# A change to a kernel

A Trainium2 kernel in Tile for eight cores. Each change is traced through the code before it is run; then its result is given, and at the end why.

## The inputs

From the reference program:

~~~python
D_MODEL = 2048
BATCH = 1
SEQ = 256
DEPTH = 2
HEAD_DIM = 128
N_Q_HEADS = 8
N_KV_HEADS = 2
GQA_GROUP = N_Q_HEADS // N_KV_HEADS
N_MEM_HEADS = 4
MEM_TOKENS = 256
SGU_GROUPS = 4
SGU_CHUNK = 128
Q_BLOCK = 128
GRID_W = 64
ROPE_THETA = 10000.0
N_BRANCH = 3
EPS = 1e-6
D_FF = -(-8 * D_MODEL // (3 * 256)) * 256
SGU_WIDTH = SGU_GROUPS * HEAD_DIM
Q_WIDTH = N_Q_HEADS * HEAD_DIM
KV_WIDTH = N_KV_HEADS * HEAD_DIM
MEM_WIDTH = N_MEM_HEADS * HEAD_DIM
GATE_WIDTH = N_BRANCH * D_MODEL
IN_WIDTH = 2 * SGU_WIDTH + Q_WIDTH + 2 * KV_WIDTH + MEM_WIDTH + GATE_WIDTH
SPLIT_IDX = [2 * SGU_WIDTH,
             2 * SGU_WIDTH + Q_WIDTH,
             2 * SGU_WIDTH + Q_WIDTH + KV_WIDTH,
             2 * SGU_WIDTH + Q_WIDTH + 2 * KV_WIDTH,
             2 * SGU_WIDTH + Q_WIDTH + 2 * KV_WIDTH + MEM_WIDTH]
kernel_name = "hybrid_gated_sgu_gqa_memxattn_encoder"
_drawn_inputs = setup_float32
def setup_float32(seed: int = 0) -> dict:
    key = jax.random.key(0)
    ks = jax.random.split(key, 24)
    f32 = jnp.float32
    def nrm(k, shape, fan_in):
        return jax.random.normal(k, shape, f32) * (fan_in ** -0.5)
    def gain(k, shape):
        return 1.0 + 0.05 * jax.random.normal(k, shape, f32)
    L = DEPTH
    return {
        "x": jax.random.normal(ks[0], (BATCH, SEQ, D_MODEL), f32),
        "mem": jax.random.normal(ks[1], (BATCH, MEM_TOKENS, D_MODEL), f32),
        "norm_mix": gain(ks[2], (L, D_MODEL)),
        "w_in": nrm(ks[3], (L, D_MODEL, IN_WIDTH), D_MODEL),
        "gate_b": 0.01 * jax.random.normal(ks[4], (L, N_BRANCH, D_MODEL), f32),
        "sgu_norm": gain(ks[5], (L, HEAD_DIM)),
        "sgu_w": nrm(ks[6], (L, SGU_GROUPS, SGU_CHUNK, SGU_CHUNK), SGU_CHUNK),
        "sgu_b": 1.0 + 0.05 * jax.random.normal(ks[7], (L, SGU_GROUPS, SGU_CHUNK), f32),
        "q_norm": gain(ks[8], (L, HEAD_DIM)),
        "k_norm": gain(ks[9], (L, HEAD_DIM)),
        "mem_norm": gain(ks[10], (L, D_MODEL)),
        "w_mem_kv": nrm(ks[11], (L, D_MODEL, 2 * MEM_WIDTH), D_MODEL),
        "mq_norm": gain(ks[12], (L, HEAD_DIM)),
        "mk_norm": gain(ks[13], (L, HEAD_DIM)),
        "w_br_sgu": nrm(ks[14], (L, SGU_WIDTH, D_MODEL), SGU_WIDTH),
        "w_br_attn": nrm(ks[15], (L, Q_WIDTH, D_MODEL), Q_WIDTH),
        "w_br_mem": nrm(ks[16], (L, MEM_WIDTH, D_MODEL), MEM_WIDTH),
        "w_out": nrm(ks[17], (L, D_MODEL, D_MODEL), D_MODEL),
        "norm_ffn": gain(ks[18], (L, D_MODEL)),
        "w_gate_up": nrm(ks[19], (L, D_MODEL, 2 * D_FF), D_MODEL),
        "w_down": nrm(ks[20], (L, D_FF, D_MODEL), D_FF),
    }
def setup_float32(seed=0):
    import zlib
    import numpy as np
    out = dict(_drawn_inputs(seed))
    spreads = {}
    factors = {'gate_b': 8.0,
     'q_norm': 8.0,
     'k_norm': 8.0,
     'mem_norm': 8.0,
     'mq_norm': 8.0,
     'mk_norm': 8.0}
    for name, (base, spread) in spreads.items():
        noise = np.random.default_rng([zlib.crc32(name.encode()), seed]).standard_normal(out[name].shape)
        drawn = base * np.exp(spread * noise) if base else spread * noise
        out[name] = __import__('jax').numpy.asarray(drawn.astype(out[name].dtype))
    for name, factor in factors.items():
        out[name] = (out[name] * factor).astype(out[name].dtype)
    return out
def setup_inputs():
    return {k: jnp.asarray(v).astype(jnp.bfloat16) for k, v in setup_float32(0).items()}
~~~

## The kernel

This version passes the check below.

~~~python
import numpy as np
import concourse.bass as bass
from concourse import mybir
BF = mybir.dt.bfloat16
F16 = mybir.dt.float16
F32 = mybir.dt.float32
ACT = mybir.ActivationFunctionType
ALU = mybir.AluOpType
AX = mybir.AxisListType
ET = mybir.EngineType
ALL = [list(range(8))]
EPS = 1e-6
D = 2048
FS = 704
def input_shard_spec():
    a = ("core_a", "core_b", "hbm")
    return {
        "gate_b": (None, None, a),
        "norm_ffn": (None, a),
        "w_out": (None, None, a),
        "w_down": (None, a, None),
        "w_br_sgu": (None, None, a),
        "w_br_attn": (None, None, a),
        "w_br_mem": (None, None, a),
    }
def rope_consts():
    half = 64
    inv = 10000.0 ** (-np.arange(0, half, 2, dtype=np.float32) / half)
    t = np.arange(256)
    ar = (t // 64).astype(np.float32)[:, None] * inv[None, :]
    ac = (t % 64).astype(np.float32)[:, None] * inv[None, :]
    c = np.concatenate([np.cos(ar), np.cos(ar), np.cos(ac), np.cos(ac)], 1)
    s = np.concatenate([-np.sin(ar), np.sin(ar), -np.sin(ac), np.sin(ac)], 1)
    o = np.stack([c, s], 0).reshape(2, 2, 128, 128).transpose(2, 0, 1, 3)
    return np.ascontiguousarray(o.astype(np.float32))
def kernel(tc, ins, outs):
    from contextlib import ExitStack
    with ExitStack() as es:
        _body(es, tc, ins, outs)
def _body(es, tc, ins, outs):
    nc = tc.nc
    out = outs[0]
    V, S, P, T, SP = nc.vector, nc.scalar, nc.gpsimd, nc.tensor, nc.sync
    pool = es.enter_context(tc.sbuf_pool(name="sb", bufs=1))
    wp = es.enter_context(tc.sbuf_pool(name="w", bufs=1))
    tp = es.enter_context(tc.sbuf_pool(name="tmp", bufs=2))
    pp = es.enter_context(tc.psum_pool(name="ps", bufs=8))
    def ps(shape, dt=F32):
        return pp.tile(shape, dt, name="ps", tag="ps")
    def sb(shape, dt, name, bufs=None, tag=None):
        kw = {"name": name}
        if tag:
            kw["tag"] = tag
        if bufs:
            kw["bufs"] = bufs
        return tp.tile(shape, dt, **kw)
    xg = pool.tile([128, 2, 8, 256], F16, name="xg")
    x1g = pool.tile([128, 2, 8, 256], F16, name="x1g")
    yg = pool.tile([128, 2, 8, 256], F16, name="yg")
    bg = pool.tile([128, 2, 8, 256], F16, name="bg")
    rb = [pool.tile([128, 8, 256], BF, name=f"rb{b}") for b in range(2)]
    g1 = pool.tile([128, 8, 268], F16, name="g1")
    vss = pool.tile([128, 2, 3], F32, name="vss")
    sg1 = pool.tile([128, 8, 2], F32, name="sg1")
    sg2 = pool.tile([128, 8, 2], F32, name="sg2")
    res = pool.tile([128, 2, 256], F32, name="res")
    ygb = yg[:].bitcast(BF)
    ident = pool.tile([128, 128], BF, name="ident")
    identh = pool.tile([128, 128], F16, name="identh")
    identf = pool.tile([128, 128], F32, name="identf")
    onesf = pool.tile([128, 128], F32, name="onesf")
    onesb = pool.tile([128, 2], BF, name="onesb")
    vecs = pool.tile([52, 128], BF, name="vecs")
    vec0 = pool.tile([16, 128], BF, name="vec0")
    vt = pool.tile([128, 68], F32, name="vt")
    rope = sb([128, 2, 2, 128], F32, "rope", bufs=1, tag="ape")
    shared = [xg[:], x1g[:], yg[:], bg[:], rb[0][:], rb[1][:], g1[:],
              sg1[:], sg2[:]]
    cc = es.enter_context(tc.collective(replica_groups=ALL, shared_outs=shared, sems=32))
    sem_i = [0]
    tick = pool.tile([1, 1], F32, name="tick")
    def bcast(dst, src, pattern, kind="repeat"):
        s = cc.sems[sem_i[0]]
        sem_i[0] += 1
        inc = cc.remote_dma_broadcast_einops(dst, src, remote_sem=s, **{kind: pattern})
        cc.wait_inc(s, inc, acquire=[dst])
    es.enter_context(tc.manual_schedule(engines={ET.PE, ET.SP, ET.DVE, ET.Activation, ET.Pool}))
    wq = []
    free = [True]
    hold = []
    def sync_dep(a, b, why):
        tc.add_manual_dep(a.ins, b.ins.name,
                          mybir.DependencyInfo(mybir.DependencyClass.Sync, mybir.DependencyReason.DATA), reason=why)
    def wdma(dst, src):
        d = SP.dma_start(out=dst, in_=src)
        if len(wq) >= 3 and not free[0]:
            sync_dep(d, wq[-3], "dma window")
        while hold:
            sync_dep(d, hold.pop(), "exchange first")
        wq.append(d)
        return d
    W = {}
    def load_small(l, parts=(0, 1, 2, 3), bs=(0, 1)):
        wi = ins["w_in"][l].rearrange("(r b p) n -> p b r n", b=2, p=128)
        if ("s", l) not in W:
            W["s", l] = [wp.tile([128, 8, 384], BF, name=f"ws{b}") for b in range(2)]
        sl = ((0, 0, 64), (64, 512, 64), (128, 2048, 128), (256, 1024, 128))
        for b in bs:
            for o, c0, n in [sl[i] for i in parts]:
                wdma(W["s", l][b][:, :, o:o + n], wi[:, b, :, bass.ds(pid * n + c0, n)])
    def load_mem(l):
        wm = ins["w_mem_kv"][l].rearrange("(k p) n -> p k n", p=128)
        t = W["m", l] = wp.tile([128, 16, 256], BF, name="wm")
        wdma(t[:, :, 0:128], wm[:, :, bass.ds((pid // 2) * 128, 128)])
        wdma(t[:, :, 128:192], wm[:, :, bass.ds(pid * 64 + 512, 64)])
    def load_gates(l, pieces=range(6)):
        wi = ins["w_in"][l].rearrange("(r b p) n -> p b r n", b=2, p=128)
        for i in pieces:
            b, br = i // 3, i % 3
            if True:
                t = wp.tile([128, 8, 256], BF, name="wg", tag="wbig", bufs=8)
                wdma(t[:], wi[:, b, :, bass.ds(pid * 256 + 3072 + br * 2048, 256)])
                W["g", l, b, br] = t
    def load_br(l, parts=(0, 1)):
        if 0 in parts:
            t = wp.tile([128, 8, 256], BF, name="wbsm")
            wdma(t[0:64], ins["w_br_sgu"][l].rearrange("(r p) n -> p r n", p=64))
            wdma(t[64:128], ins["w_br_mem"][l].rearrange("(r p) n -> p r n", p=64))
            W["bsm", l] = t
        if 1 in parts:
            t = wp.tile([128, 8, 256], BF, name="wba")
            wdma(t[:], ins["w_br_attn"][l].rearrange("(r p) n -> p r n", p=128))
            W["ba", l] = t
    def load_out(l, bs=(0, 1)):
        wo = ins["w_out"][l].rearrange("(r b p) n -> p b r n", b=2, p=128)
        for b in bs:
            t = wp.tile([128, 8, 256], BF, name=f"wo{b}")
            wdma(t[:], wo[:, b])
            W["o", l, b] = t
    def load_gu(l, pieces):
        wu = ins["w_gate_up"][l].rearrange("(r b p) n -> p b r n", b=2, p=128)
        for i in pieces:
            b, h = i // 4, i % 4
            if True:
                t = wp.tile([128, 2, 2 * FS], BF, name="wu", tag="wbig", bufs=8)
                R2 = slice(2 * h, 2 * h + 2)
                wdma(t[:, :, 0:FS], wu[:, b, R2, bass.ds(pid * FS, FS)])
                wdma(t[:, :, FS + 64:2 * FS], wu[:, b, R2, bass.ds(pid * FS + 5632, FS - 64)])
                SP.dma_start(out=t[:, :, FS:FS + 64], in_=wu[:, b, R2, bass.ds(pid * FS + 5632 + FS - 64, 64)])
                W["u", l, b, h] = t
    def load_down(l):
        wd = ins["w_down"][l]
        for j in range(5):
            t = wp.tile([128, 2048], BF, name=f"wd{j}")
            wdma(t[:], wd[j * 128:j * 128 + 128])
            W["d", l, j] = t
        t = wp.tile([128, 2, 512], BF, name="wd5")
        v = wd[640:704].rearrange("p (q i c) -> i p q c", i=2, c=512)
        for i in range(2):
            wdma(t[64 * i:64 * i + 64], v[i])
        W["d", l, 5] = t
    xs = [wp.tile([128, 8, 256], BF, name=n)[:].rearrange("p r t -> p (r t)") for n in ("wbsm", "wba")]
    ms = [wp.tile([128, 8, 256], BF, name=n)[:].rearrange("p r t -> p (r t)") for n in ("wo0", "wo1")]
    xown = sb([128, 2, 256], BF, "xown", bufs=1, tag="ysb")
    mown = sb([128, 2, 256], BF, "mown", bufs=1, tag="sqd")
    xr = ins["x"].rearrange("b (c p) d -> p (b c) d", p=128)
    mr = ins["mem"].rearrange("b (c p) d -> p (b c) d", p=128)
    wdma(xs[0], xr[:, 0])
    wdma(xs[1], xr[:, 1])
    SP.dma_start(out=vec0[:], in_=ins["norm_mix"][0].rearrange("(k p) -> k p", p=128))
    pid = nc.partition_id()
    S.dma_start(out=vecs[0:32], in_=ins["mem_norm"].rearrange("l (k p) -> (l k) p", p=128))
    S.dma_start(out=vecs[32:34], in_=ins["norm_mix"][1][bass.ds(pid * 256, 256)].rearrange("(k p) -> k p", p=128))
    S.dma_start(out=vecs[34:38], in_=ins["norm_ffn"].rearrange("l (k p) -> (l k) p", p=128))
    S.dma_start(out=vecs[38:50], in_=ins["gate_b"].rearrange("l x (k p) -> (l x k) p", p=128))
    S.dma_start(out=vecs[50:52], in_=ins["sgu_b"][:, bass.ds(pid // 2, 1), :].rearrange("l o p -> (l o) p"))
    rc = nc.inline_tensor(rope_consts(), name="ropeconst")
    gq = sb([128, 4, 2, 128], BF, "gq", bufs=1, tag="mpe")
    gsg = pool.tile([128, 2, 64], BF, name="gsg")
    swr = sb([128, 2, 128], BF, "swr", bufs=1, tag="vsel")
    load_small(0, (0, 1, 2))
    free[0] = False
    load_gates(0, [0])
    for i, nm in enumerate(("q_norm", "k_norm", "mq_norm", "mk_norm")):
        SP.dma_start(out=gq[:, i], in_=ins[nm][:, :].partition_broadcast(128))
    SP.dma_start(out=mown[:], in_=ins["mem"][:, :, bass.ds(pid * 256, 256)].rearrange("b (c p) d -> p (b c) d", p=128))
    SP.dma_start(out=rope[:], in_=rc[:, :, :, :])
    load_small(0, (3,))
    SP.dma_start(out=gsg[:],
                 in_=ins["sgu_norm"][:, bass.ds((pid % 2) * 64, 64)].partition_broadcast(128))
    SP.dma_start(out=swr[:], in_=ins["sgu_w"][:, bass.ds(pid // 2, 1), :, :].rearrange("l o p q -> p (l o) q"))
    load_gates(0, [1])
    wdma(ms[0], mr[:, 0])
    wdma(ms[1], mr[:, 1])
    load_mem(0)
    load_gates(0, [2, 3, 4, 5])
    load_br(0)
    mhalf = pool.tile([128, 2], F32, name="mhalf")
    V.memset(mhalf[:], -0.5)
    V.memset(onesf[:], 1.0)
    V.memset(onesb[:], 1.0)
    P.memset(identf[:], 0.0)
    P.affine_select(out=identf[:], in_=identf[:], compare_op=ALU.not_equal, fill=1.0, base=0,
                    pattern=[[-1, 128]], channel_multiplier=1)
    V.tensor_copy(ident[:], identf[:])
    V.tensor_copy(identh[:], identf[:])
    mh6 = pool.tile([128, 6], F32, name="mh6")
    V.memset(mh6[:], -0.5)
    def rstd_from(dst, ss, n, m=1.0):
        w = dst.shape[-1]
        P.tensor_scalar(dst, ss, m / n, EPS * m, ALU.mult, ALU.add)
        P.tensor_tensor(dst, dst, mh6[:, 0:w], ALU.pow)
    pv0 = ps([128, 1024], BF)
    T.transpose(pv0[:, 0:16], vec0[:], ident[0:16, 0:16])
    V.tensor_copy(vt[:, 0:16], pv0[:, 0:16])
    gl = sb([128, 1], F32, "gl", bufs=1)
    def act_table(fn):
        S.activation(gl[:], mhalf[:, 0:1], fn)
    act_table(ACT.Gelu)
    for c in range(2):
        P.tensor_copy(xown[:, c, :], xs[c][:, bass.ds(pid * 256, 256)])
    warm = ps([128, 256])
    for k4 in range(4):
        t = ps([128, 4, 256], BF)
        for j in range(4):
            for c in range(2):
                T.transpose(t[:, j, c * 128:(c + 1) * 128], xs[c][:, (k4 * 4 + j) * 128:(k4 * 4 + j + 1) * 128], ident[:])
        for j in range(4):
            k = k4 * 4 + j
            if j < 3:
                V.tensor_scalar(xg[:, k % 2, k // 2, :], t[:, j, :], vt[:, k:k + 1], None, ALU.mult)
            else:
                S.activation(xg[:, k % 2, k // 2, :], t[:, j, :], ACT.Copy, scale=vt[:, k:k + 1])
    junk = yg[:, 0].rearrange("p r t -> p (r t)")
    ssq = pool.tile([128, 2], F32, name="ssq")
    rs = pool.tile([128, 2], F32, name="rs")
    for c in range(2):
        S.activation(junk, xs[c], ACT.Square, accum_out=ssq[:, c:c + 1])
    rstd_from(rs[:], ssq[:], D)
    for i in range(14):
        T.matmul(warm[:], ident[:], xs[0][:, 0:256], start=True, stop=True)
    tabs = [pool.tile([128, 4, 2, 128], F16, name=f"tab{l}") for l in range(2)]
    gmm = pool.tile([128, 2, 128], F32, name="gmm")
    gsf = pool.tile([128, 2, 64], F32, name="gsf")
    swT = pool.tile([128, 2, 128], BF, name="swT")
    def late_prep():
        pv = ps([128, 1024], BF)
        T.transpose(pv[:, 0:52], vecs[:], ident[0:52, 0:52])
        V.tensor_copy(vt[:, 16:68], pv[:, 0:52])
        t = ps([128, 4, 256], BF)
        for b in range(2):
            for c in range(2):
                T.transpose(t[:, b, c * 128:(c + 1) * 128], xown[:, c, b * 128:(b + 1) * 128], ident[:])
        V.tensor_copy(res[:], t[:, 0:2, :])
        t = ps([128, 1024], BF)
        for l in range(2):
            T.transpose(t[:, l * 128:(l + 1) * 128], swr[:, l, :], ident[:])
        V.tensor_copy(swT[:], t[:, 0:256].rearrange("p (l q) -> p l q", l=2))
        V.tensor_scalar(gsf[:], gsg[:], 128 ** 0.5, None, ALU.mult)
        P.tensor_tensor(gmm[:], gq[:, 2], gq[:, 3], ALU.mult)
    def rope_tabs(E, l):
        tab = tabs[l]
        for i in range(2):
            g = gq[:, i, l, :]
            gb = g.unsqueeze(1).broadcast_to([128, 2, 128])
            E.tensor_tensor(tab[:, 2 * i], rope[:, 0], gb, ALU.mult)
            gv = g.rearrange("p (h s d) -> p h s d", h=2, s=2)
            for c in range(2):
                tv = tab[:, 2 * i + 1, c, :].rearrange("p (h s d) -> p h s d", h=2, s=2)
                rv = rope[:, 1, c, :].rearrange("p (h s d) -> p h s d", h=2, s=2)
                for x in range(2):
                    E.tensor_tensor(tv[:, :, x, :], rv[:, :, x, :], gv[:, :, 1 - x, :], ALU.mult)
    memT = pool.tile([128, 16, 256], BF, name="memT")
    mssq = pool.tile([128, 2], F32, name="mssq")
    rsm = pool.tile([128, 2], F32, name="rsm")
    def mem_prep():
        ts = []
        for k4 in range(4):
            t = ps([128, 4, 256], BF)
            for j in range(4):
                for c in range(2):
                    T.transpose(t[:, j, c * 128:(c + 1) * 128], ms[c][:, (k4 * 4 + j) * 128:(k4 * 4 + j + 1) * 128], ident[:])
            ts.append(t)
        return ts
    memT0 = yg[:].rearrange("p b r t -> p (b r) t")
    def mem_copy0(ts, k4):
        for j in range(4):
            k = k4 * 4 + j
            if j < 2:
                V.tensor_scalar(memT0[:, k, :], ts[k4][:, j, :], vt[:, 16 + k:17 + k], None, ALU.mult)
            else:
                S.activation(memT0[:, k, :], ts[k4][:, j, :], ACT.Copy, scale=vt[:, 16 + k:17 + k])
    def mem_copy(ts, k4):
        if k4 % 2:
            S.activation(memT[:, k4 * 4:k4 * 4 + 4, :], ts[k4][:], ACT.Copy)
        else:
            V.tensor_copy(memT[:, k4 * 4:k4 * 4 + 4, :], ts[k4][:])
    MK = {}
    outw = []
    tick_a1 = []
    MKT = {}
    MKS = {}
    def mem_scale(E, l, hs=(0, 1)):
        wm = W["m", l]
        for h in hs:
            k = slice(h * 8, h * 8 + 8)
            E.tensor_tensor(wm[:, k, 0:192].bitcast(F16), wm[:, k, 0:192],
                            vt[:, 16 + 16 * l + 8 * h:24 + 16 * l + 8 * h].unsqueeze(2).broadcast_to([128, 8, 192]), ALU.mult)
    def mem_kv(l):
        wms = W["m", l][:].bitcast(F16) if l else W["m", l]
        mT = memT if l else memT0
        t = ps([128, 2, 192])
        def mm(k, c):
            T.matmul(t[:, c, :], mT[:, k, c * 128:(c + 1) * 128], wms[:, k, 0:192], start=(k == 0 and c == 0),
                     stop=(k == 15 and c == 1))
        return t, [lambda k=k, c=c: mm(k, c) for k in range(16) for c in range(2)]
    def mem_evac(l, t):
        mks = sb([128, 2, 128], F32, "mksel", bufs=1)
        mvo = pool.tile([128, 2, 64], F16, name=f"mvo{l}")
        for c in range(2):
            V.tensor_scalar(mks[:, c, :], t[:, c, 0:128], rsm[:, c:c + 1], None, ALU.mult)
        for c in range(2):
            V.tensor_scalar(mvo[:, c, :], t[:, c, 128:192], rsm[:, c:c + 1], None, ALU.mult)
        MK[l] = mvo
        return mks
    def mk_prep1(mksel):
        st = sb([128, 2], F32, "mkst")
        jk = sb([128, 128], BF, "jk")
        for c in range(2):
            S.activation(jk[:], mksel[:, c, :], ACT.Square, accum_out=st[:, c:c + 1])
        rstd_from(st[:], st[:], 128)
        return mksel, st
    def mk_prep2(l, mksel, st):
        mkn = sb([128, 2, 128], F32, "mkn", bufs=1)
        t = ps([128, 512], F32)
        for c in range(2):
            V.scalar_tensor_tensor(mkn[:, c, :], mksel[:, c, :], st[:, c:c + 1], gmm[:, l, :], ALU.mult, ALU.mult)
            T.transpose(t[:, c * 128:(c + 1) * 128], mkn[:, c, :], identf[:])
        return t
    def mk_prep3(t):
        mkT = sb([128, 2, 256], F16, "mkT", bufs=1)
        V.tensor_copy(mkT[:, 0, :], t[:, 0:256])
        V.tensor_tensor(mkT[:, 1, :], t[:, 0:256], mkT[:, 0, :], ALU.subtract)
        return mkT
    def make_rsbc(rs_, E=V):
        t = ps([128, 2, 128])
        for c in range(2):
            dg = sb([128, 128], F32, "dg", bufs=2)
            E.tensor_scalar(dg[:], identf[:], rs_[:, c:c + 1], None, ALU.mult)
            T.matmul(t[:, c, :], onesf[:], dg[:], start=True, stop=True)
        o = sb([128, 256], F32, "rsbc")
        return o, lambda: S.activation(o[:], t[:].rearrange("p c t -> p (c t)"), ACT.Copy)
    def softmax_exp(scores, scale, pref):
        nb = sb([128, 2], F32, pref + "nb")
        mx = sb([128, 2], F32, pref + "mx")
        pe = [sb([128, 256], F16, f"{pref}pe{c}", bufs=1) for c in range(2)]
        sm = [sb([128, 1], F32, f"{pref}sm{c}") for c in range(2)]
        for c in range(2):
            V.reduce_max(mx[:, c:c + 1], scores[c][:], axis=AX.X)
            V.scalar_tensor_tensor(nb[:, c:c + 1], mx[:, c:c + 1], -1.0, scale[:, c:c + 1], ALU.mult, ALU.mult)
            S.activation(pe[c][:], scores[c][:], ACT.Exp, bias=nb[:, c:c + 1], scale=scale[:, c:c + 1],
                         accum_out=sm[c][:])
        return pe, sm
    def softmax_T(pe, sm, pref, mid=None):
        t = [ps([128, 256]) for _ in range(2)]
        for c in range(2):
            dg = sb([128, 128], F16, "dgs", bufs=4)
            rc_ = sb([128, 1], F32, pref + f"rc{c}")
            V.reciprocal(rc_[:], sm[c][:])
            V.tensor_scalar(dg[:], identh[:], rc_[:], None, ALU.mult)
            for kc in range(2):
                T.matmul(t[kc][:, c * 128:(c + 1) * 128], pe[c][:, kc * 128:(kc + 1) * 128], dg[:],
                         start=True, stop=True)
            if c == 0 and mid:
                mid()
        pt = [sb([128, 256], F16, pref + f"pt{kc}", bufs=1) for kc in range(2)]
        V.tensor_copy(pt[0][:], t[0][:])
        S.activation(pt[1][:], t[1][:], ACT.Copy)
        return pt
    def make_gates(l):
        psg = {}
        def gate_mm(b):
            for br in range(3):
                for R in range(8):
                    for blk in range(2):
                        def f(b=b, br=br, R=R, blk=blk):
                            if br not in psg:
                                psg[br] = ps([128, 2, 256])
                            T.matmul(psg[br][:, blk, :], W["g", l, b, br][:, R, blk * 128:(blk + 1) * 128],
                                     xg[:, b, R, :], start=(b == 0 and R == 0 and blk == 0),
                                     stop=(b == 1 and R == 7 and blk == 1))
                        yield f
        q = list(gate_mm(0)) + list(gate_mm(1))
        def pump(n):
            for _ in range(n):
                if q:
                    q.pop(0)()
        return psg, pump
    def layer(l, rs, chunk, filler, pre=None):
        tab = tabs[l]
        psg, pump = G[l]
        psA = pre[0] if pre else [ps([128, 384]) for _ in range(2)]
        def small(b, cols=((0, 384),), hook=None):
            for c0, c1 in cols:
                for c in range(2):
                    for R in range(8 if c == 0 and b == 0 and pre else 0, 8):
                        T.matmul(psA[c][:, c0:c1], xg[:, b, R, c * 128:(c + 1) * 128], W["s", l][b][:, R, c0:c1],
                                 start=(b == 0 and R == 0), stop=(b == 1 and R == 7 and c1 == 384))
                    if c == 0 and hook:
                        hook()
        def small_k(c0, c1):
            if True:
                for k in range(16):
                    for c in range(2):
                        T.matmul(psA[c][:, c0:c1], xg[:, k % 2, k // 2, c * 128:(c + 1) * 128],
                                 W["s", l][k % 2][:, k // 2, c0:c1], start=(k == 0), stop=(k == 15))
        r2 = lambda x: x[:].rearrange("p c (r d) -> p r c d", r=2)
        qv = lambda x: x.rearrange("p c (h s d) -> p (c h) s d", h=2, s=2)
        def rope_ops(dst, z, ti, pref):
            ra = sb([128, 2, 128], F16, "ra", bufs=2)
            rb_ = sb([128, 2, 128], F16, "rbt", bufs=2)
            V.tensor_tensor(ra[:], z[:], tab[:, ti], ALU.mult)
            for i in range(2):
                V.tensor_tensor(qv(rb_[:])[:, :, i, :], qv(z[:])[:, :, 1 - i, :], qv(tab[:, ti + 1])[:, :, i, :], ALU.mult)
            V.tensor_tensor(dst[:], ra[:], rb_[:], ALU.add)
        if l == 0:
            small_k(0, 256)
            rsb = rs
        else:
            mkp = mk_prep1(MKS[1])
            pump(8)
            small(0, hook=rs[0])
            rsb = rs[1]()
            pump(4)
            small(1, ((0, 256), (256, 384)))
        sendt = sb([128, 268], F16, "send", bufs=1)
        send = sendt[:, 0:256].rearrange("p (c d) -> p c d", c=2)
        uv = sb([128, 2, 128], F16, "uv", bufs=1)
        jk = sb([128, 256], BF, "jk")
        jv = sb([128, 128], BF, "jv")
        if l == 0:
            for c in range(2):
                S.activation(jk[:], mown[:, c, :], ACT.Square, accum_out=vss[:, c, 2:3])
        for c in range(2):
            S.activation(uv[:, c, :], psA[c][:, 0:128], ACT.Gelu, scale=rsb[:, c:c + 1])
            V.tensor_scalar(send[:, c, 0:128], psA[c][:, 128:256], rsb[:, c:c + 1], None, ALU.mult)
            V.scalar_tensor_tensor(jv[:], send[:, c, 0:128], 1.0, send[:, c, 0:128], ALU.mult, ALU.mult,
                                   accum_out=vss[:, c, 1:2])
            S.activation(jk[:, 0:64], uv[:, c, 64:128], ACT.Square, accum_out=vss[:, c, 0:1])
        sv = sendt[:, 256:268].bitcast(BF).rearrange("p (c j n) -> p c j n", n=2, j=3)
        V.tensor_copy(sv[:, :, :, 0], vss[:])
        V.tensor_tensor(sv[:, :, :, 1], vss[:], sv[:, :, :, 0], ALU.subtract)
        bcast(g1[:], sendt[:], "R p d -> S p R d")
        chunk("g1")
        if l == 0:
            pump(16)
            late_prep()
            small_k(256, 384)
        else:
            pump(16)
        zq = sb([128, 2, 128], F16, "zq", bufs=1)
        qss = sb([128, 2], F32, "qss", bufs=1)
        for c in range(2):
            S.activation(zq[:, c, :], psA[c][:, 256:384], ACT.Copy, scale=rsb[:, c:c + 1])
        qr = sb([128, 2, 128], F16, "qr", bufs=1)
        rope_ops(qr, zq, 0, "q")
        for c in range(2):
            S.activation(jk[:, 0:128], psA[c][:, 256:384], ACT.Square, scale=rsb[:, c:c + 1], accum_out=qss[:, c:c + 1])
        qs = sb([128, 2], F32, "qs", bufs=1)
        act_table(ACT.Exp)
        t = ps([128, 1024], F16)
        for c in range(2):
            T.transpose(t[:, c * 128:(c + 1) * 128], qr[:, c, :], identh[:])
        qT = sb([128, 256], F16, "qT", bufs=1)
        S.activation(qT[:], t[:, 0:256], ACT.Copy)
        if l == 0:
            pump(10)
        else:
            pump(6)
            mkt = mk_prep2(1, *mkp)
            pump(4)
        vsel = sb([128, 2, 128], F16, "vsel", bufs=1)
        qsel = sb([128, 2, 128], F16, "qsel", bufs=1)
        ss6 = sb([128, 6], F32, "ss6", bufs=1)
        kst, mst, sst = ss6[:, 0:2], ss6[:, 2:4], ss6[:, 4:6]
        kslot, qslot = bass.ds(pid // 4, 1), bass.ds(pid // 2 + 4, 1)
        def gstat(dst, sel, j):
            V.tensor_reduce(dst, g1[:, sel, 256:268].bitcast(BF).rearrange("p r (c j n) -> p c j r n", n=2, j=3)[:, :, j],
                            axis=AX.XY, op=ALU.add)
        def slot(sel):
            return g1[:, sel, 0:256].rearrange("p r (c d) -> p (r c) d", c=2)
        gstat(kst, kslot, 1)
        V.tensor_single_scalar(kst, kst, 128 * EPS, ALU.add)
        P.tensor_tensor(kst, kst, mh6[:, 0:2], ALU.pow)
        V.tensor_copy(qsel[:], slot(qslot))
        rstd_from(qs[:], qss[:], 128)
        gstat(mst, qslot, 1)
        gstat(sst, bass.ds((pid // 2) * 2, 2), 0)
        rstd_from(ss6[:, 2:6], ss6[:, 2:6], 128, 128.0)
        P.tensor_copy(vsel[:], slot(bass.ds(pid // 4 + 2, 1)))
        if l == 0:
            gstat(rsm[:], slice(0, 8), 2)
            rstd_from(rsm[:], rsm[:], D)
        t = ps([128, 1024], F16)
        for c in range(2):
            T.transpose(t[:, c * 128:(c + 1) * 128], qsel[:, c, :], identh[:])
        mqT = sb([128, 256], F16, "mqT", bufs=1)
        S.activation(mqT[:], t[:, 0:256], ACT.Copy)
        kr = sb([128, 2, 128], F16, "kr", bufs=1)
        rope_ops(kr, slot(kslot), 2, "k")
        if l == 1:
            pump(5)
        t = ps([128, 2, 128])
        for c in range(2):
            dk = sb([128, 128], F16, "dgs", bufs=4)
            V.tensor_scalar(dk[:], identh[:], kst[:, c:c + 1], None, ALU.mult)
            T.matmul(t[:, c, :], kr[:, c, :], dk[:], start=True, stop=True)
        kT = sb([128, 256], F16, "kT", bufs=1)
        V.tensor_copy(kT[:], t[:].rearrange("p c t -> p (c t)"))
        if l == 0:
            pump(6)
        else:
            MKT[1] = mk_prep3(mkt)
            pump(4)
        sc = [ps([128, 256]) for _ in range(2)]
        for c in range(2):
            T.matmul(sc[c][:], qT[:, c * 128:(c + 1) * 128], kT[:], start=True, stop=True)
        def mem_scores():
            smc = [ps([128, 256]) for _ in range(2)]
            for c in range(2):
                for i in range(2):
                    T.matmul(smc[c][:], mqT[:, c * 128:(c + 1) * 128], MKT[l][:, i, :], start=(i == 0), stop=(i == 1))
            return smc
        if l == 1:
            smc = mem_scores()
        pea, sma = softmax_exp(sc, qs[:], "a")
        if l == 1:
            pem, smm = softmax_exp(smc, mst, "m")
        vh = sb([128, 2, 64], F16, "vh", bufs=1)
        for c in range(2):
            V.scalar_tensor_tensor(vh[:, c, :], uv[:, c, 64:128], sst[:, c:c + 1], gsf[:, l, :], ALU.mult, ALU.mult)
        if l == 1:
            pump(7)
        pta = softmax_T(pea, sma, "a", (lambda: pump(3)) if l else None)
        t2 = ps([128, 2, 64])
        for c in range(2):
            T.matmul(t2[:, c, :], swT[:, l, :], vh[:, c, :], start=True, stop=True)
        ysb = sb([128, 2, 256], F16, "ysb", bufs=1)
        if l == 0:
            mts = mem_prep()
            for k4 in range(4):
                mem_copy0(mts, k4)
        else:
            pump(5)
        t = ps([128, 256])
        for kc in range(2):
            T.matmul(t[:], vsel[:, kc, :], pta[kc][:], start=(kc == 0), stop=(kc == 1))
        if l == 1:
            ptm = softmax_T(pem, smm, "m")
        S.activation(ysb[:, 0, :], t[:], ACT.Copy)
        bcast(bg[:, 0], ysb[:, 0, :], "R p t -> S p R t")
        chunk("bg0")
        ysg = sb([128, 2, 64], F16, "ysg", bufs=1)
        for c in range(2):
            V.scalar_tensor_tensor(ysg[:, c, :], t2[:, c, :], vt[:, 66 + l:67 + l], uv[:, c, 0:64], ALU.add, ALU.mult)
        if l == 0:
            for k4 in range(4):
                mem_copy(mts, k4)
            tmk, mms = mem_kv(0)
            for f in mms:
                f()
            mkp = mk_prep1(mem_evac(0, tmk))
            pump(16)
            mkt = mk_prep2(0, *mkp)
            MKT[0] = mk_prep3(mkt)
            pump(8)
            smc = mem_scores()
            pem, smm = softmax_exp(smc, mst, "m")
            pump(16)
            ptm = softmax_T(pem, smm, "m")
        pump(4)
        ty = ps([128, 1024], F16)
        for c in range(2):
            T.transpose(ty[0:64, c * 128:(c + 1) * 128], ysg[:, c, :], identh[:])
        V.tensor_copy(ysb[0:64, 1, :], ty[0:64, 0:256])
        t = ps([128, 256])
        for kc in range(2):
            T.matmul(t[64:128, :], MK[l][:, kc, :], ptm[kc][:], start=(kc == 0), stop=(kc == 1))
        S.activation(ysb[64:128, 1, :], t[64:128, :], ACT.Copy)
        bcast(bg[:, 1], ysb[:, 1, :], "R p t -> S p R t")
        chunk("bg")
        rsbc, rsbc_evac = make_rsbc(rsb)
        rsbc_evac()
        pump(96)
        gt = {}
        hb = sb([128, 6], F32, "hb", bufs=1)
        V.tensor_single_scalar(hb[:], vt[:, 54 + 6 * l:60 + 6 * l], 0.5, ALU.mult)
        for br in (1, 0, 2):
            tt = sb([128, 2, 256], F16, "gtt", bufs=2)
            V.tensor_tensor(tt[:], psg[br][:], rsbc[:].unsqueeze(1).broadcast_to([128, 2, 256]), ALU.mult)
            g = sb([128, 2, 256], F16, f"gt{br}", bufs=1)
            for blk in range(2):
                S.activation(g[:, blk, :], tt[:, blk, :], ACT.Tanh, bias=hb[:, 2 * br + blk:2 * br + blk + 1], scale=0.5)
            gt[br] = g
        ysend = sb([128, 2, 256], F16, "ysend", bufs=1)
        for blk in range(2):
            pa = ps([128, 256])
            for R in range(8):
                T.matmul(pa[:], W["ba", l][:, R, blk * 128:(blk + 1) * 128], bg[:, 0, R, :], start=(R == 0), stop=(R == 7))
            psg_ = ps([128, 256])
            pm_ = ps([128, 256])
            cs = slice(blk * 128, (blk + 1) * 128)
            for R in range(8):
                T.matmul(psg_[:], W["bsm", l][0:64, R, cs], bg[0:64, 1, R, :], start=(R == 0), stop=(R == 7))
                T.matmul(pm_[:], W["bsm", l][64:128, R, cs], bg[64:128, 1, R, :], start=(R == 0), stop=(R == 7))
            ta = sb([128, 256], F16, "ta", bufs=6, tag="f1")
            tb = sb([128, 256], F16, "tb", bufs=6, tag="f1")
            td = sb([128, 256], F16, "td", bufs=6, tag="f1")
            V.scalar_tensor_tensor(ta[:], gt[1][:, blk, :], 1.0, pa[:], ALU.add, ALU.mult)
            V.scalar_tensor_tensor(tb[:], gt[0][:, blk, :], 1.0, psg_[:], ALU.add, ALU.mult)
            V.tensor_tensor(ta[:], ta[:], tb[:], ALU.add)
            V.scalar_tensor_tensor(td[:], gt[2][:, blk, :], 1.0, pm_[:], ALU.add, ALU.mult)
            V.tensor_tensor(ysend[:, blk, :], ta[:], td[:], ALU.add)
            bcast(yg[:, blk], ysend[:, blk, :], "R p t -> S p R t")
        chunk("yg")
        filler(0)
        po = [ps([128, 256]) for _ in range(2)]
        x1s = sb([128, 2, 256], F16, "x1s", bufs=1, tag="xsd")
        sq = sb([128, 2, 256], BF, "sq", bufs=1, tag="sqd")
        for blk in range(2):
            for R in range(8):
                T.matmul(po[blk][:], W["o", l, 0][:, R, blk * 128:(blk + 1) * 128], yg[:, 0, R, :], start=(R == 0), stop=False)
        for blk in range(2):
            for R in range(8):
                T.matmul(po[blk][:], W["o", l, 1][:, R, blk * 128:(blk + 1) * 128], yg[:, 1, R, :], start=False, stop=(R == 7))
            V.scalar_tensor_tensor(res[:, blk, :], po[blk][:], 0.5, res[:, blk, :], ALU.mult, ALU.add)
            V.tensor_scalar(x1s[:, blk, :], res[:, blk, :], vt[:, 50 + 2 * l + blk:51 + 2 * l + blk], None, ALU.mult)
            bcast(x1g[:, blk], x1s[:, blk, :], "R p t -> S p R t")
            S.activation(sq[:, blk, :], res[:, blk, :], ACT.Square)
        filler(1)
        chunk("x1")
        return sq
    def stat_bcast(sq, dst):
        t = ps([128, 2, 2])
        for c in range(2):
            for blk in range(2):
                T.matmul(t[:, c, 0:1], sq[:, blk, c * 128:(c + 1) * 128], onesb[:, 0:1], start=(blk == 0), stop=(blk == 1))
        st = sb([128, 2], F32, "stt")
        V.tensor_copy(st[:], t[:, :, 0])
        bcast(dst[:], st[:], "R p c -> S p R c")
    def stat_rs(src):
        r = sb([128, 2], F32, "rstot")
        V.tensor_reduce(r[:], src[:].rearrange("p r c -> p c r"), axis=AX.X, op=ALU.add)
        rstd_from(r[:], r[:], D)
        return r
    def ffn(l, sq, chunk, mid):
        pairs = [ps([128, 2, 256]) for _ in range(5)]
        tail = ps([128, 256])
        def gu(j, b, R):
            w = W["u", l, b, R // 2][:, R % 2]
            if j < 5:
                for ab in range(2):
                    c0 = ab * (FS + 64) + j * 128
                    T.matmul(pairs[j][:, ab, :], w[:, c0:c0 + 128], x1g[:, b, R, :],
                             start=(b == 0 and R == 0 and ab == 0), stop=(b == 1 and R == 7 and ab == 1))
            else:
                T.matmul(tail[:], w[:, 640:768], x1g[:, b, R, :], start=(b == 0 and R == 0), stop=(b == 1 and R == 7))
        for h in range(4):
            for j in range(6):
                for R in range(2 * h, 2 * h + 2):
                    gu(j, 0, R)
            if h == 0:
                stat_bcast(sq, sg1)
                rs1 = stat_rs(sg1)
            if h == 2:
                rb1, rb1_evac = make_rsbc(rs1)
                rb1_evac()
                mid()
        hs = {}
        for j in (5, 0, 1, 2, 3, 4):
            for R in range(2):
                gu(j, 1, R)
        for j in (5, 0, 1, 2, 3, 4):
            for R in range(2, 8):
                gu(j, 1, R)
            n = 128 if j < 5 else 64
            pa = pairs[j][:, 0, :] if j < 5 else tail[0:64, :]
            pb = pairs[j][:, 1, :] if j < 5 else tail[64:128, :]
            t1 = sb([128, 256], F16, "t1", bufs=6, tag="f1")
            th = sb([128, 256], F16, "th", bufs=6, tag="f1")
            t2 = sb([128, 256], F16, "t2", bufs=6, tag="f1")
            h = sb([128, 256], BF, f"h{j}", bufs=1)
            V.tensor_tensor(t1[0:n], pa, rb1[0:n], ALU.mult)
            S.activation(th[0:n], t1[0:n], ACT.Tanh, scale=0.5)
            V.scalar_tensor_tensor(t2[0:n], pb, 0.5, rb1[0:n] if j < 5 else rb1[64:128], ALU.mult, ALU.mult)
            V.scalar_tensor_tensor(t1[0:n], th[0:n], 1.0, t1[0:n], ALU.add, ALU.mult)
            (V if j >= 3 and j < 5 else P).tensor_tensor(h[0:n], t1[0:n], t2[0:n], ALU.mult)
            if j == 5:
                V.tensor_copy(h[64:128], h[0:64])
            hs[j] = h
        x2s = sb([128, 2, 256], F16 if l == 0 else BF, "x2s", bufs=1, tag="xsd")
        sq2 = sb([128, 2, 256], BF, "sq2", bufs=1, tag="sqd")
        def down(b, Rps, hook=None):
            ts = {Rp: ps([128, 2, 256]) for Rp in Rps}
            def mm(Rp, i, j):
                d0 = (4 * Rp + 2 * i + b) * 128
                if j < 5:
                    w, hh = W["d", l, j][:, d0:d0 + 128], hs[j][:]
                else:
                    hf = slice(64 * (Rp % 2), 64 * (Rp % 2) + 64)
                    w, hh = W["d", l, 5][hf, Rp // 2, i * 256 + b * 128:i * 256 + b * 128 + 128], hs[5][hf]
                T.matmul(ts[Rp][:, i, :], w, hh, start=(j == 0 and i == 0), stop=(j == 4 and i == 1))
            for Rp in Rps:
                for i in range(2):
                    for j in (0, 1, 2):
                        mm(Rp, i, j)
                if hook and Rp == Rps[0]:
                    hook()
            for i in range(2):
                for Rp in Rps:
                    mm(Rp, i, 5)
            for Rp in Rps:
                for i in range(2):
                    for j in (3, 4):
                        mm(Rp, i, j)
                if Rp == 3 and b == 1:
                    S.activation(ygb[:, b, 6, :], ts[Rp][:, 0, :], ACT.Copy)
                    V.tensor_copy(ygb[:, b, 7, :], ts[Rp][:, 1, :])
                elif Rp % 2:
                    V.tensor_copy(ygb[:, b, 2 * Rp:2 * Rp + 2, :], ts[Rp][:])
                else:
                    S.activation(ygb[:, b, 2 * Rp:2 * Rp + 2, :], ts[Rp][:], ACT.Copy)
        def fold(b):
            if l == 0:
                t = ps([128, 256])
                for R in range(8):
                    T.matmul(t[:], ident[:], rb[b][:, R, :], start=(R == 0), stop=(R == 7))
                V.tensor_tensor(res[:, b, :], t[:], res[:, b, :], ALU.add)
                V.tensor_scalar(x2s[:, b, :], res[:, b, :], vt[:, 48 + b:49 + b], None, ALU.mult)
                bcast(xg[:, b], x2s[:, b, :], "R p t -> S p R t")
                S.activation(sq2[:, b, :], res[:, b, :], ACT.Square)
                return
            tt = [ps([128, 128]) for _ in range(2)]
            for c in range(2):
                cs = slice(c * 128, (c + 1) * 128)
                T.matmul(tt[c][:], res[:, b, cs], identf[:], start=True, stop=False)
            for c in range(2):
                cs = slice(c * 128, (c + 1) * 128)
                for R in range(8):
                    T.matmul(tt[c][:], rb[b][:, R, cs], ident[:], start=False, stop=(R == 7))
            fin = x2s[:, b, :].rearrange("p (c d) -> p c d", c=2)
            fv = xg[:, b].bitcast(BF).rearrange("p r (c d) -> p c r d", c=2)
            ov = out[0].rearrange("(c p) (r b d) -> b c p r d", p=128, b=2, d=128)
            for c in range(2):
                V.tensor_copy(fin[:, c], tt[c][:])
                bcast(fv[:, c], fin[:, c], "R p d -> S p R d")
            for c in range(2):
                if b == 0 and c == 1:
                    outw.append(lambda: SP.dma_start(out=ov[0, 1], in_=fv[:, 1]))
                else:
                    SP.dma_start(out=ov[b, c], in_=fv[:, c])
        if l == 0:
            act_table(ACT.Gelu)
        down(0, (0, 1))
        down(0, (2, 3))
        bcast(rb[0][:], ygb[:, 0], "R p S t -> S p R t", kind="rearrange")
        chunk("a0")
        def f0():
            fold(0)
            chunk("f0")
        down(1, (0, 1))
        if l == 1:
            f0()
        down(1, (2, 3), f0 if l == 0 else None)
        if l == 0:
            bcast(rb[1][:], ygb[:, 1], "R p S t -> S p R t", kind="rearrange")
        else:
            for c in range(2):
                cs = slice(c * 128, (c + 1) * 128)
                bcast(rb[1][:, :, cs], ygb[:, 1, :, cs], "R p S t -> S p R t", kind="rearrange")
        chunk("a1")
        fold(1)
        chunk("f1")
        return sq2
    rope_tabs(V, 0)
    def chunk0(w):
        hold.append(P.memset(tick[:], 0.0))
        if w in ("g1", "bg0"):
            hold.clear()
        elif w == "bg":
            load_mem(1)
            mem_scale(P, 1, (0,))
            load_out(0)
        elif w == "yg":
            mem_scale(P, 1, (1,))
            load_gu(0, [0])
        elif w == "x1":
            load_gu(0, range(1, 8))
            load_down(0)
            load_small(1)
            load_gates(1, [0, 1, 2, 3])
        elif w == "a0":
            pass
        elif w == "a1":
            load_gates(1, [4])
            for f in m1[1][24:]:
                f()
            MKS[1] = mem_evac(1, m1[0])
            psA = [ps([128, 384]) for _ in range(2)]
            for R in range(8):
                T.matmul(psA[0][:], xg[:, 0, R, 0:128], W["s", 1][0][:, R, :], start=(R == 0), stop=False)
            pre1.append(psA)
    def chunk1(w):
        tk = P.memset(tick[:], 0.0)
        if w == "a1":
            sync_dep(outw[0](), tk, "exchange first")
            return
        hold.append(tk)
        if w == "g1":
            load_gates(1, [5])
            load_br(1)
            load_out(1)
        elif w == "bg":
            load_gu(1, [0, 1])
        elif w == "yg":
            load_gu(1, [2])
        elif w == "x1":
            load_gu(1, range(3, 8))
            load_down(1)
    m1 = []
    G = [make_gates(0), make_gates(1)]
    pre1 = []
    def fill0(i):
        if i == 0:
            m1.extend(mem_kv(1))
            for f in m1[1][:16]:
                f()
        else:
            for f in m1[1][16:24]:
                f()
    def mid0():
        rope_tabs(P, 1)
    def none(*a):
        pass
    sq = layer(0, rs, chunk0, fill0)
    sq2 = ffn(0, sq, chunk0, mid0)
    def stat_l1():
        stat_bcast(sq2, sg2)
        hold.append(P.memset(tick[:], 0.0))
    rs_l1 = (stat_l1, lambda: stat_rs(sg2))
    sq = layer(1, rs_l1, chunk1, none, pre1)
    ffn(1, sq, chunk1, none)
~~~

## The check

Each version is built for the chip and then run in the instruction-level simulator with its race detector on. The run must end, and the outputs must be finite and agree with the reference within bounds. A version can fail by a data race, a semaphore race, a deadlock, NaN or inf, wrong values, a read of memory that it has not written, or a refusal by the build. The simulator fills memory that was never written with NaN and refuses most reads of bytes that still belong to an earlier tile. Tile gives a tile its slot at its first write; tiles of one tag take their slots in the order in which the code first writes them, while other ready work may be reordered; a deadlock over slots is found when the kernel is built.

## Change 1, to the kernel above

~~~diff
--- before.py
+++ after.py
@@ -180,7 +180,7 @@
     swr = sb([128, 2, 128], BF, "swr", bufs=1, tag="vsel")
     load_small(0, (0, 1, 2))
     free[0] = False
-    load_gates(0, [0])
+    load_gates(0, [0, 1])
     for i, nm in enumerate(("q_norm", "k_norm", "mq_norm", "mk_norm")):
         SP.dma_start(out=gq[:, i], in_=ins[nm][:, :].partition_broadcast(128))
     SP.dma_start(out=mown[:], in_=ins["mem"][:, :, bass.ds(pid * 256, 256)].rearrange("b (c p) d -> p (b c) d", p=128))
@@ -189,11 +189,11 @@
     SP.dma_start(out=gsg[:],
                  in_=ins["sgu_norm"][:, bass.ds((pid % 2) * 64, 64)].partition_broadcast(128))
     SP.dma_start(out=swr[:], in_=ins["sgu_w"][:, bass.ds(pid // 2, 1), :, :].rearrange("l o p q -> p (l o) q"))
-    load_gates(0, [1])
+    load_gates(0, [2])
     wdma(ms[0], mr[:, 0])
     wdma(ms[1], mr[:, 1])
     load_mem(0)
-    load_gates(0, [2, 3, 4, 5])
+    load_gates(0, [3, 4, 5])
     load_br(0)
     mhalf = pool.tile([128, 2], F32, name="mhalf")
     V.memset(mhalf[:], -0.5)
@@ -273,28 +273,25 @@
     memT = pool.tile([128, 16, 256], BF, name="memT")
     mssq = pool.tile([128, 2], F32, name="mssq")
     rsm = pool.tile([128, 2], F32, name="rsm")
-    def mem_prep():
-        ts = []
-        for k4 in range(4):
-            t = ps([128, 4, 256], BF)
-            for j in range(4):
-                for c in range(2):
-                    T.transpose(t[:, j, c * 128:(c + 1) * 128], ms[c][:, (k4 * 4 + j) * 128:(k4 * 4 + j + 1) * 128], ident[:])
-            ts.append(t)
-        return ts
+    def mem_prep(k4):
+        t = ps([128, 4, 256], BF)
+        for j in range(4):
+            for c in range(2):
+                T.transpose(t[:, j, c * 128:(c + 1) * 128], ms[c][:, (k4 * 4 + j) * 128:(k4 * 4 + j + 1) * 128], ident[:])
+        return t
     memT0 = yg[:].rearrange("p b r t -> p (b r) t")
-    def mem_copy0(ts, k4):
+    def mem_copy0(t, k4):
         for j in range(4):
             k = k4 * 4 + j
             if j < 2:
-                V.tensor_scalar(memT0[:, k, :], ts[k4][:, j, :], vt[:, 16 + k:17 + k], None, ALU.mult)
+                V.tensor_scalar(memT0[:, k, :], t[:, j, :], vt[:, 16 + k:17 + k], None, ALU.mult)
             else:
-                S.activation(memT0[:, k, :], ts[k4][:, j, :], ACT.Copy, scale=vt[:, 16 + k:17 + k])
-    def mem_copy(ts, k4):
-        if k4 % 2:
-            S.activation(memT[:, k4 * 4:k4 * 4 + 4, :], ts[k4][:], ACT.Copy)
+                S.activation(memT0[:, k, :], t[:, j, :], ACT.Copy, scale=vt[:, 16 + k:17 + k])
+    def mem_copy(t, k4):
+        if k4 == 3:
+            S.activation(memT[:, k4 * 4:k4 * 4 + 4, :], t[:], ACT.Copy)
         else:
-            V.tensor_copy(memT[:, k4 * 4:k4 * 4 + 4, :], ts[k4][:])
+            V.tensor_copy(memT[:, k4 * 4:k4 * 4 + 4, :], t[:])
     MK = {}
     outw = []
     tick_a1 = []
@@ -356,13 +353,14 @@
         pe = [sb([128, 256], F16, f"{pref}pe{c}", bufs=1) for c in range(2)]
         sm = [sb([128, 1], F32, f"{pref}sm{c}") for c in range(2)]
         for c in range(2):
-            V.reduce_max(mx[:, c:c + 1], scores[c][:], axis=AX.X)
+            V.reduce_max(mx[:, c:c + 1], scores[c], axis=AX.X)
             V.scalar_tensor_tensor(nb[:, c:c + 1], mx[:, c:c + 1], -1.0, scale[:, c:c + 1], ALU.mult, ALU.mult)
-            S.activation(pe[c][:], scores[c][:], ACT.Exp, bias=nb[:, c:c + 1], scale=scale[:, c:c + 1],
+            S.activation(pe[c][:], scores[c], ACT.Exp, bias=nb[:, c:c + 1], scale=scale[:, c:c + 1],
                          accum_out=sm[c][:])
         return pe, sm
     def softmax_T(pe, sm, pref, mid=None):
-        t = [ps([128, 256]) for _ in range(2)]
+        tt = ps([128, 2, 256])
+        t = [tt[:, i, :] for i in range(2)]
         for c in range(2):
             dg = sb([128, 128], F16, "dgs", bufs=4)
             rc_ = sb([128, 1], F32, pref + f"rc{c}")
@@ -374,8 +372,8 @@
             if c == 0 and mid:
                 mid()
         pt = [sb([128, 256], F16, pref + f"pt{kc}", bufs=1) for kc in range(2)]
-        V.tensor_copy(pt[0][:], t[0][:])
-        S.activation(pt[1][:], t[1][:], ACT.Copy)
+        V.tensor_copy(pt[0][:], t[0])
+        S.activation(pt[1][:], t[1], ACT.Copy)
         return pt
     def make_gates(l):
         psg = {}
@@ -453,7 +451,7 @@
         bcast(g1[:], sendt[:], "R p d -> S p R d")
         chunk("g1")
         if l == 0:
-            pump(16)
+            pump(32)
             late_prep()
             small_k(256, 384)
         else:
@@ -474,7 +472,7 @@
         qT = sb([128, 256], F16, "qT", bufs=1)
         S.activation(qT[:], t[:, 0:256], ACT.Copy)
         if l == 0:
-            pump(10)
+            pump(6)
         else:
             pump(6)
             mkt = mk_prep2(1, *mkp)
@@ -518,18 +516,20 @@
         kT = sb([128, 256], F16, "kT", bufs=1)
         V.tensor_copy(kT[:], t[:].rearrange("p c t -> p (c t)"))
         if l == 0:
-            pump(6)
+            pump(5)
         else:
             MKT[1] = mk_prep3(mkt)
             pump(4)
-        sc = [ps([128, 256]) for _ in range(2)]
-        for c in range(2):
-            T.matmul(sc[c][:], qT[:, c * 128:(c + 1) * 128], kT[:], start=True, stop=True)
+        sct = ps([128, 2, 256])
+        sc = [sct[:, i, :] for i in range(2)]
+        for c in range(2):
+            T.matmul(sc[c], qT[:, c * 128:(c + 1) * 128], kT[:], start=True, stop=True)
         def mem_scores():
-            smc = [ps([128, 256]) for _ in range(2)]
+            smt = ps([128, 2, 256])
+            smc = [smt[:, i, :] for i in range(2)]
             for c in range(2):
                 for i in range(2):
-                    T.matmul(smc[c][:], mqT[:, c * 128:(c + 1) * 128], MKT[l][:, i, :], start=(i == 0), stop=(i == 1))
+                    T.matmul(smc[c], mqT[:, c * 128:(c + 1) * 128], MKT[l][:, i, :], start=(i == 0), stop=(i == 1))
             return smc
         if l == 1:
             smc = mem_scores()
@@ -539,7 +539,10 @@
         vh = sb([128, 2, 64], F16, "vh", bufs=1)
         for c in range(2):
             V.scalar_tensor_tensor(vh[:, c, :], uv[:, c, 64:128], sst[:, c:c + 1], gsf[:, l, :], ALU.mult, ALU.mult)
-        if l == 1:
+        if l == 0:
+            pump(5)
+            mts = [mem_prep(0), mem_prep(1)]
+        else:
             pump(7)
         pta = softmax_T(pea, sma, "a", (lambda: pump(3)) if l else None)
         t2 = ps([128, 2, 64])
@@ -547,9 +550,10 @@
             T.matmul(t2[:, c, :], swT[:, l, :], vh[:, c, :], start=True, stop=True)
         ysb = sb([128, 2, 256], F16, "ysb", bufs=1)
         if l == 0:
-            mts = mem_prep()
-            for k4 in range(4):
-                mem_copy0(mts, k4)
+            for k4 in range(2):
+                mem_copy0(mts[k4], k4)
+            for k4 in range(2):
+                mem_copy(mts[k4], k4)
         else:
             pump(5)
         t = ps([128, 256])
@@ -564,11 +568,15 @@
         for c in range(2):
             V.scalar_tensor_tensor(ysg[:, c, :], t2[:, c, :], vt[:, 66 + l:67 + l], uv[:, c, 0:64], ALU.add, ALU.mult)
         if l == 0:
-            for k4 in range(4):
-                mem_copy(mts, k4)
+            mts = [mem_prep(2), mem_prep(3)]
+            for k4 in range(2):
+                mem_copy0(mts[k4], 2 + k4)
+            for k4 in range(2):
+                mem_copy(mts[k4], 2 + k4)
             tmk, mms = mem_kv(0)
             for f in mms:
                 f()
+            chunk("mkv")
             mkp = mk_prep1(mem_evac(0, tmk))
             pump(16)
             mkt = mk_prep2(0, *mkp)
@@ -787,8 +795,10 @@
         hold.append(P.memset(tick[:], 0.0))
         if w in ("g1", "bg0"):
             hold.clear()
+        elif w == "mkv":
+            hold.clear()
+            load_mem(1)
         elif w == "bg":
-            load_mem(1)
             mem_scale(P, 1, (0,))
             load_out(0)
         elif w == "yg":
~~~

### Trace

1. Hunks in order.
- Gate loads: the order of pieces 0..5 (tag "wbig", 8 slots) is kept; piece 1 moves before the small SP loads, piece 2 before `ms`.
- `mem_prep(k4)` returns one bank; `mem_copy0` and `mem_copy` take that tile; copy 1 moves from Scalar to Vector.
- `softmax_exp` takes APs; `softmax_T` puts both halves in one `[128, 2, 256]` bank.
- Pumps of layer 0: 16/10/6 become 32/6/5, plus a new 5.
- `sc` and `smc` each become one bank.
- `mem_prep` is split into tiles 0,1 before `softmax_T` and 2,3 after "bg0".
- `chunk("mkv")` is new; `load_mem(1)` moves into it from "bg".

2. Gate loads. Do the pumps read pieces already written? `pump(32)` issues br 0 (16 matmuls) and br 1 (16), needing pieces 0 and 1, both queued on SP before `gq`. `pump(6)` is number 33 to 38 and creates `psg[2]` from piece 2, queued before `ms`. The pumps of 5 and 5 end at 48, so b=0 closes exactly. b=1 pieces 3, 4, 5 are first touched by the `pump(16)` after `mk_prep1`. Six tiles fit in eight slots, and each gate `wdma` here adds only a wait on an older DMA, through `wq[-3]`. No gate load waits on a later reader.

3. Shared bank in `sct`. `[128, 2, 256]` fp32 is 2 × 256 × 4 = 2048 bytes, exactly one bank. Can the second `start=True` spoil the first half? The Trainium skill's page on PSUM says that `first_mm` clears bits over the bank, not data. `sc[0]` is complete in one matmul and nothing accumulates onto it afterwards, so its data stays.

4. `smc` does accumulate: the order is c=0 i=0 (start), c=0 i=1 (add), c=1 i=0 (start, bits cleared), c=1 i=1 (add). Half 0 already holds both terms when its bits go. Half 1's add sees its own bit set by i=0. The inner loop being `i` is what makes this right.

5. `softmax_T`: four matmuls, each `start=True, stop=True`, into four disjoint 128-column pieces of `tt`. In layer 1 `pump(3)` comes between them, but it writes `psg` banks. No partial sum exists to lose.

6. Bank conflict between engines. With both chunks in one bank, Vector `reduce_max` for c=1 can meet Scalar `Exp` for c=0 in the same bank and quadrants, a pair that the PSUM page of the Trainium skill lists as a collision, reads included. Tile orders any same-bank pair of two engines within one tensor, and both halves are slices of `sct` (or `smt`, `tt`), so the pair is serialised. The `pt[0]` Vector copy and `pt[1]` Scalar copy fall under the same tracking. The cost is time only.

7. AP handling. `scores[c]`, `t[0]` and `t[kc][:, ...]` are all slices of 3-D tiles, the first two of shape [128, 256]. All callers of `softmax_exp` pass such lists (`sc`, and `smc` from `mem_scores`). No caller still passes a bare tile.

8. PSUM slots in layer 0, eight in all. At `late_prep`: `psA` 2, `psg` 2, then three temporaries, giving 7. At `pump(6)`: `psg[2]` comes in, and `psA` goes after the Scalar `Square`s issued earlier. At `sct`: `psg` 3 + 1 = 4. `mem_prep(0)`, `(1)`: 6. `tt`: 7. `t2`: 8. The `vsel` output `t` is the ninth. Could it wait for ever? It needs `sct` back; its readers, `reduce_max` and `Exp`, stand earlier on Vector and Scalar and need only already issued matmuls. So `t` takes that slot.

9. Then `mem_prep(2)` and `(3)` need two slots with `psg` 3, mts 2, `tt`, `t2`, `t` held. `tt` goes after the two `pt` copies, `t` after the `ysb` copy, `t2` after `ysg`, mts 0,1 after `mem_copy`; all are issued before these transposes and none needs a later PE instruction. `tmk` follows with `psg` 3 + mts 2 + 1 = 6. Later temporaries are fewer than before. Layer 1 likewise uses fewer banks for scores.

10. Memory tiles. First pair: `mem_copy0(mts[k4], k4)` for 0, 1 writes `memT0` rows 0..7; second pair with `2 + k4` writes 8..15, scaled by `vt` 16..31, which `late_prep` wrote. `memT` gets blocks 0..3 the same way: three on Vector, block 3 on Scalar. `mem_kv(0)` follows all of them. The rebinding of `mts` comes after both copies of the first pair. `ms` (tags wo0, wo1) is last read by `mem_prep(3)`, and `load_out(0)` is later, in "bg".

11. Does `memT0`, which is `yg`, meet a remote write? A peer's `yg` broadcast needs every core's `bg[:, 1]`, and this core sends that after `ptm`, which depends on `mem_kv(0)`. The ordering survives.

12. `chunk("mkv")`. `load_mem(1)` writes tag "wm", one slot, held by `W["m", 0]`. Its last readers are the 32 matmuls run by `for f in mms: f()` directly above, so SP waits on issued PE work only. `W["m", 1]` is set before `mem_scale(P, 1, (0,))` in "bg". The hold: the memset is appended, then `hold.clear()`, so the load has no exchange dependency. In "bg", the new memset precedes `mem_scale` on Pool and is popped by `load_out`'s first `wdma`; the earlier memset never waits on that load. Only a priority edge was dropped, not a data edge.

13. Pump total: 48 + 16 + 8 + 16 + 4 = 92, and `pump(96)` drains the last 4, so the stop matmul of each `psg` is issued before the gates read it.

14. Weighing: no fault was found. The riskiest new access is two score halves sharing a bank with accumulation in `mem_scores`; the inner `for i in range(2)` with `start=(i == 0)` closes it. Next is the exact fit of eight slots at the `vsel` matmul, closed by the earlier readers of `sct`. The forecast is a pass.

Verdict before the run: it passes the check (chance of passing: 91 in 100).

### Result

The version passed the check.

## Why change 1 passed

A near version deadlocked:

~~~text
concourse.bass_interp.DeadlockException: Deadlock detected!
Tile ps_571 (needed by I-577, InstMatmult from kernel.py::372) is waiting for a slot of tag 'ps' (without tag= or offset=, a tile's tag is its name) of pool 'ps' (bufs=8); all of that tag's slots are held by ps_359, ps_376, ps_460, ps_534, ps_543, ps_552, ps_561, ps_570.
Tile wm_656 (needed by I-657, InstDMACopy from kernel.py::95) is waiting for a slot of tag 'wm' (without tag= or offset=, a tile's tag is its name) of pool 'w' (bufs=1); all of that tag's slots are held by wm_182.
If the tiles on a line above must be live at the same time, raise bufs= for their tag or give some of them another tag.
[cut]
~~~

From that version to this one (the hunks that bear on the fault; 2 others are left out):

~~~diff
--- before.py
+++ after.py
@@ -274,26 +274,23 @@
     mssq = pool.tile([128, 2], F32, name="mssq")
     rsm = pool.tile([128, 2], F32, name="rsm")
-    def mem_prep():
-        ts = []
-        for k4 in range(4):
-            t = ps([128, 4, 256], BF)
-            for j in range(4):
-                for c in range(2):
-                    T.transpose(t[:, j, c * 128:(c + 1) * 128], ms[c][:, (k4 * 4 + j) * 128:(k4 * 4 + j + 1) * 128], ident[:])
-            ts.append(t)
-        return ts
+    def mem_prep(k4):
+        t = ps([128, 4, 256], BF)
+        for j in range(4):
+            for c in range(2):
+                T.transpose(t[:, j, c * 128:(c + 1) * 128], ms[c][:, (k4 * 4 + j) * 128:(k4 * 4 + j + 1) * 128], ident[:])
+        return t
     memT0 = yg[:].rearrange("p b r t -> p (b r) t")
-    def mem_copy0(ts, k4):
+    def mem_copy0(t, k4):
         for j in range(4):
             k = k4 * 4 + j
             if j < 2:
-                V.tensor_scalar(memT0[:, k, :], ts[k4][:, j, :], vt[:, 16 + k:17 + k], None, ALU.mult)
+                V.tensor_scalar(memT0[:, k, :], t[:, j, :], vt[:, 16 + k:17 + k], None, ALU.mult)
             else:
-                S.activation(memT0[:, k, :], ts[k4][:, j, :], ACT.Copy, scale=vt[:, 16 + k:17 + k])
-    def mem_copy(ts, k4):
-        if k4 % 2:
-            S.activation(memT[:, k4 * 4:k4 * 4 + 4, :], ts[k4][:], ACT.Copy)
+                S.activation(memT0[:, k, :], t[:, j, :], ACT.Copy, scale=vt[:, 16 + k:17 + k])
+    def mem_copy(t, k4):
+        if k4 == 3:
+            S.activation(memT[:, k4 * 4:k4 * 4 + 4, :], t[:], ACT.Copy)
         else:
-            V.tensor_copy(memT[:, k4 * 4:k4 * 4 + 4, :], ts[k4][:])
+            V.tensor_copy(memT[:, k4 * 4:k4 * 4 + 4, :], t[:])
     MK = {}
     outw = []
@@ -357,11 +354,12 @@
         sm = [sb([128, 1], F32, f"{pref}sm{c}") for c in range(2)]
         for c in range(2):
-            V.reduce_max(mx[:, c:c + 1], scores[c][:], axis=AX.X)
+            V.reduce_max(mx[:, c:c + 1], scores[c], axis=AX.X)
             V.scalar_tensor_tensor(nb[:, c:c + 1], mx[:, c:c + 1], -1.0, scale[:, c:c + 1], ALU.mult, ALU.mult)
-            S.activation(pe[c][:], scores[c][:], ACT.Exp, bias=nb[:, c:c + 1], scale=scale[:, c:c + 1],
+            S.activation(pe[c][:], scores[c], ACT.Exp, bias=nb[:, c:c + 1], scale=scale[:, c:c + 1],
                          accum_out=sm[c][:])
         return pe, sm
     def softmax_T(pe, sm, pref, mid=None):
-        t = [ps([128, 256]) for _ in range(2)]
+        tt = ps([128, 2, 256])
+        t = [tt[:, i, :] for i in range(2)]
         for c in range(2):
             dg = sb([128, 128], F16, "dgs", bufs=4)
@@ -542,5 +542,5 @@
         if l == 0:
             pump(5)
-            mts = mem_prep()
+            mts = [mem_prep(0), mem_prep(1)]
         else:
             pump(7)
@@ -551,6 +551,8 @@
         ysb = sb([128, 2, 256], F16, "ysb", bufs=1)
         if l == 0:
-            for k4 in range(4):
-                mem_copy0(mts, k4)
+            for k4 in range(2):
+                mem_copy0(mts[k4], k4)
+            for k4 in range(2):
+                mem_copy(mts[k4], k4)
         else:
             pump(5)
@@ -567,6 +569,9 @@
             V.scalar_tensor_tensor(ysg[:, c, :], t2[:, c, :], vt[:, 66 + l:67 + l], uv[:, c, 0:64], ALU.add, ALU.mult)
         if l == 0:
-            for k4 in range(4):
-                mem_copy(mts, k4)
+            mts = [mem_prep(2), mem_prep(3)]
+            for k4 in range(2):
+                mem_copy0(mts[k4], 2 + k4)
+            for k4 in range(2):
+                mem_copy(mts[k4], 2 + k4)
             tmk, mms = mem_kv(0)
             for f in mms:
~~~

The change could most easily have broken at the eight slots of PSUM tag `ps` around `softmax_T`. Gates of all three branches are now open, because `pump(32)`, `pump(6)` and `pump(5)` pass 32 matmuls, so `psg` holds three slots until the gates are read.

The near version's `mts = mem_prep()` wrote four tiles before `softmax_T`. Its message maps as follows. By the hunk headers, line 372 of the near version is the `T.matmul` of `softmax_T`. ps_359, ps_376 and ps_460 are `psg`: 376 is 359 plus one tile and the 16 matmuls of a branch. ps_534, ps_543, ps_552 and ps_561 are the mem tiles, since each is followed by eight transposes. ps_570 is the first tile of `t = [ps([128, 256]) for _ in range(2)]`, and ps_571 the second. That is 3 + 4 + 1 = 8, and I-577 needs a ninth. The mem tiles are freed only by copies written later, and the copy of ps_570 needs a matmul written after I-577. All five engines are in `manual_schedule`, so nothing steps around it. The wm_656 line follows: wm_182 is still needed by `mem_kv(0)`, behind the stuck matmul.

This version writes `mts = [mem_prep(0), mem_prep(1)]` and one bank `tt`: 3 + 2 + 1 = 6. Both copies of that pair are written before the `vsel` matmul. In the kernel before the change, 32 pumped matmuls left `psg` at two, and `mem_prep()` stood after `softmax_T`.

The trace in hindsight. The forecast was right. Steps 8 and 9 decided it: slots held, and releases needing no later matmul. Step 14 put the shared score bank first, but the near run shows the slot count was the tighter risk.

Step 2 is false where it says "b=1 pieces 3, 4, 5 are first touched by the `pump(16)` after `mk_prep1`". That pump is matmuls 49 to 64, piece 3 only. Piece 4 starts at 65 in `pump(8)`, and piece 5 at 81 in the second `pump(16)`. The other counts hold: 48, 92, 96, and 2048 bytes per bank.

The pass settles the slot doubts in the build. It settles nothing about bank sharing on the chip, which is not run.

To carry over. When a change opens long-lived PSUM tiles earlier or moves a group of transposes ahead of another step under a manual schedule, count the tag's held slots at each first write and check that every release is written before the matmul that needs it and waits on no later one.
